# A change to a kernel

A Trainium2 kernel in raw Bass. Each change is traced through the code before it is run; then its result is given, and at the end why.

## The inputs

From the reference program:

~~~python
D_MODEL = 2048
BATCH = 1
SEQ = 256
DEPTH = 1
MIX_WIDTH = D_MODEL
DIFF_WIDTH = MIX_WIDTH // 2
MLA_WIDTH = MIX_WIDTH - DIFF_WIDTH
DIFF_HEAD_DIM = 64
DIFF_V_DIM = 2 * DIFF_HEAD_DIM
DIFF_HEADS = DIFF_WIDTH // DIFF_V_DIM
DIFF_ROT_DIM = DIFF_HEAD_DIM // 4
ROPE_THETA = 500000.0
LAMBDA_INIT_STD = 0.1
MLA_V_DIM = 128
MLA_HEADS = MLA_WIDTH // MLA_V_DIM
MLA_NOPE_DIM = 128
MLA_ROPE_DIM = 64
MLA_ROPE_THETA = 10000.0
Q_LORA_RANK = D_MODEL // 4
KV_LORA_RANK = D_MODEL // 8
D_FF = 4 * D_MODEL
Q_BLOCK = 128
NORM_EPS = 1e-6
N_MOD = 6
DIFF_Q_COLS = DIFF_HEADS * 2 * DIFF_HEAD_DIM
DIFF_K_COLS = DIFF_HEADS * 2 * DIFF_HEAD_DIM
DIFF_V_COLS = DIFF_HEADS * DIFF_V_DIM
IN_COLS = DIFF_Q_COLS + DIFF_K_COLS + DIFF_V_COLS + Q_LORA_RANK + KV_LORA_RANK + MLA_ROPE_DIM
HEAD_DIM = 128
MOBA_HEADS = 8
MOBA_BLOCK = 256
MOBA_TOPK = 3
DSA_HEADS = 8
IDX_HEADS = 16
IDX_DIM = 64
DSA_TOPK_MAX = 256
D_FF_2 = 4 * D_MODEL
ROPE_THETA_2 = 10000.0
Q_CHUNK = 32
RMS_EPS = 1e-6
def setup_inputs(seed=0):
    out = dict(first_inputs(seed))
    for name, value in second_inputs(seed + 1).items():
        if name != "x":
            out[name + "_2"] = value
    return out
def setup_inputs(seed=0):
    import zlib
    import numpy as np
    out = dict(_drawn_inputs(seed))
    spreads = {}
    factors = {'g_norm_mix': 5.476,
     'lambda_q1': 3.966,
     'lambda_k1': 5.527,
     'lambda_q2': 8.0,
     'lambda_k2': 8.0,
     'g_diff_sub': 4.765,
     'g_q_a': 8.0,
     'g_kv_a': 6.742,
     'g_norm_ffn': 2.827,
     'g_pre_mix_2': 2.905,
     'g_post_mix_2': 16.339,
     'g_pre_ffn_2': 49.662,
     'g_post_ffn_2': 89.151}
    for name, (base, spread) in spreads.items():
        noise = np.random.default_rng([zlib.crc32(name.encode()), seed]).standard_normal(out[name].shape)
        drawn = base * np.exp(spread * noise) if base else spread * noise
        out[name] = __import__('jax').numpy.asarray(drawn.astype(out[name].dtype))
    for name, factor in factors.items():
        out[name] = (out[name] * factor).astype(out[name].dtype)
    return out
~~~

## The kernel

This version passes the check below. Parts that the changes do not touch are left out, as marked.

~~~python
from contextlib import ExitStack
import numpy as np
import concourse.bass as bass
from concourse import mybir
ALU = mybir.AluOpType
ACT = mybir.ActivationFunctionType
AX = mybir.AxisListType
F32 = mybir.dt.float32
F32R = mybir.dt.float32r
I32 = mybir.dt.int32
P = 128
D = 2048
S = 256
QT = S // P
KT = D // P
EPS = 1e-6
HEADS = 8
# ... lines 18 to 22 left out
LAMBDA_INIT = 0.2
# ... lines 24 to 30 left out
CK = 2
NC = 512
CHUNK = CK * NC
FULL, HALF = KT // CK, KT // CK // 2
RAW, SPLIT = 4, 4
MIDDLE = 4
START = 4
ADA = 2
# ... lines 39 to 45 left out
    first, chunk, group = {}, 0, 0
    for name, groups, chunks in phases:
        first[name] = (chunk, group)
        chunk, group = chunk + chunks, group + groups
    first["end"] = (chunk, group)
    return first
def constants():
    def turn(dim, half, width=P):
# ... lines 54 to 79 left out
    at, n = {}, 0
    for name, m in parts:
        at[name] = (n, n + m.shape[1])
# ... lines 83 to 97 left out
def build(nc, A, out, at):
# ... lines 99 to 108 left out
    with ctx:
        def sb(name, shape, dt=F32):
            return ctx.enter_context(nc.sbuf_tensor(name, shape, dt))
        def sem(name):
            return ctx.enter_context(nc.semaphore(name))
        xT = sb("xT", [P, KT, S])
        acts = sb("acts", [P, KT, 2 * S], F32R)
# ... lines 116 to 120 left out
        consts = sb("consts_sb", [P, at["inv_d"][1]])
        vecs = sb("vecs", [P, VECS])
        mods = sb("mods", [P, 2 * N_MOD * KT])
        silu = sb("silu", [P, 3 * KT])
# ... lines 125 to 130 stand in the diff
        work = sb("work", [P, 7, 4 * S])
        with nc.sbuf_tensor("proj", [P, 56, S], F32) as proj:
            pass
        y = sb("y", [P, KT, S])
        f_acts = sb("f_acts", [P, KT, 2 * S], F32R)
        ps = ctx.enter_context(nc.psum_tensor("ps", [P, 8, 512], F32))
# ... lines 137 to 139 left out
        ident, ones = const("ident"), const("ones")
# ... lines 141 to 143 left out
        v_st = work[:, 2, :].rearrange("p (t n) -> p t n", n=NC)
        scores = [work[:, 3 + t, :].rearrange("p (j n) -> p j n", n=S) for t in range(QT)]
        pT = work[:, 5:7, :].rearrange("p t (j n) -> p t j n", n=S)
        ada_acc = lambda a: work[:, 2 * a:2 * a + 2, :].rearrange("p a n -> p (a n)")
# ... lines 148 to 153 stand in the diff
        pos_i = cross[0:1, 0, :].bitcast(I32)
        pos_f = cross[0:1, 1, :]
        pos = work[:, 4, 0:S]
        ang = [work[:, 4, (1 + k) * S:(2 + k) * S] for k in range(3)]
        norm_tmp = proj[:, 32:48, :]
        sq_sum, sq_piece = proj[:, 48:52, :], [proj[:, 52:56, :], cross]
        start_ring = [proj[:, 16 + 8 * k:24 + 8 * k, :].rearrange("p t n -> p (t n)") for k in range(START)]
        DQ, DK, DV, QL, KL, KPE, VM, QN, QR, KN = 0, 8, 16, 24, 28, 52, 24, 32, 40, 44
        MQ, MK, MV, SQ, SK, SV, QI = 0, 8, 16, 24, 32, 40, 48
# ... lines 163 to 168 stand in the diff
        ada_landed = [sem(f"ada_landed{i}") for i in range(ADA)]
        hi_ready, lo_ready, weights_used = sem("hi_ready"), sem("lo_ready"), sem("weights_used")
        group_out = sem("group_out")
        squared, ff_hi, gate_exp, gate_plus, gated = (sem(n) for n in ("squared", "ff_hi", "gate_exp", "gate_plus", "gated"))
        relued = sem("relued")
        y_summed = sem("y_summed")
        ada_used, acc_cleared, seg_reduced, mod_ready = (sem(n) for n in ("ada_used", "acc_cleared", "seg_reduced", "mod_ready"))
        vecs_turned, vecs_ready, silu_exp, silu_ready = (sem(n) for n in ("vecs_turned", "vecs_ready", "silu_exp", "silu_ready"))
        lam_exp_in, lam_exp, lam_row, lam_spread, lam_ready = (sem(n) for n in ("lam_exp_in", "lam_exp", "lam_row", "lam_spread", "lam_ready"))
        pos_ready, pos_spread, pos_copied, pool_step, angle_ready, sin_ready = (
            sem(n) for n in ("pos_ready", "pos_spread", "pos_copied", "pool_step", "angle_ready", "sin_ready"))
        x_turned, x_ready = sem("x_turned"), sem("x_ready")
        dve_link = sem("dve_link")
        sq_ready, sq_added, sum_ready, sum_spread, normed, n_hi, acts_ready, cols_ready = (
            sem(n) for n in ("sq_ready", "sq_added", "sum_ready", "sum_spread", "normed", "n_hi", "acts_ready", "cols_ready"))
        mean_ready, root_taken = sem("mean_ready"), sem("root_taken")
        x_updated = sem("x_updated")
        turned, rope_step, roped, staged, q_staged, scored, masked, row_max, neg_max, exp_done, inv_sum, second_scaled, probs_ready = (
# ... lines 187 to 193 stand in the diff
        y_turned, y_copied = sem("y_turned"), sem("y_copied")
        PARTS = {first[p][0] + c: k for p, k in (("kvlat", 2), ("qb", 4), ("ki2", 2)) for c in range(FULL)}
        def landed(n):
# ... lines 197 to 210 left out
        split0, count = {}, 0
# ... lines 212 to 219 left out
        def _(sp):
            n_consts = 0
            def load(dst, src):
                sp.dma_start(dst, src).then_inc(consts_landed, 16)
# ... lines 224 to 258 left out
            def loop(phase, w, col, pairs, per=FULL):
                n0 = first[phase][0]
                with sp.Fori(0, pairs) as i:
                    groups(n0, i * (2 * per), w, i * (2 * NC) + col, per)
# ... lines 263 to 281 left out
            loop("out1", tiled["w_out"], 0, 2)
# ... lines 283 to 292 left out
            groups(first["v2a"][0], 0, w, 4 * NC, FULL)
# ... lines 294 to 296 left out
            for c in range(FULL):
                n = first["ki2"][0] + c
                rows = w[:, CK * c:CK * c + CK, 14 * NC:14 * NC + 80]
                chunk(n, 0, (slot(n, 144)[:, :, IDX_DIM:144], rows), (slot(n, 144)[:, :, 0:IDX_DIM], rows[:, :, 0:IDX_DIM]))
            loop("gates", w, 14 * NC + 80, 4)
            loop("moba", tiled["w_moba_out_2"], 0, 2, HALF)
# ... lines 303 to 312 stand in the diff
            step = [0]
            def segment(n0, w, seg):
                half = D // ADA
# ... lines 316 to 324 left out
            def link(ins):
                step[0] += 1
                ins.then_inc(pool_step, 1)
                pool.wait_ge(pool_step, step[0])
# ... lines 329 to 336 left out
            for k, inv in enumerate(("inv_m", "inv_d")):
                link(nc.gpsimd.tensor_scalar(ang[0], pos, const(inv), None, ALU.mult))
                for s, lead in enumerate((0.25, 0.0)):
# ... lines 340 to 343 left out
                    src = ang[0]
                    for c in (c1, c2, c3):
                        link(nc.gpsimd.tensor_scalar(ang[2], ang[1], -c, None, ALU.mult))
                        link(nc.gpsimd.tensor_tensor(a, src, ang[2], ALU.add))
                        src = a
# ... lines 349 to 356 left out
        def _(act):
            def split_chunk(n, d=0):
                if n >= END:
                    return
                act.wait_ge(raw_landed[n % RAW], landed(n) + d * (16 // RAW))
                if n >= SPLIT:
                    act.wait_ge(weights_used, n - SPLIT + 1 + d)
                nc.scalar.activation(hi[n % SPLIT][:, :], raw[n % RAW][:, :], ACT.Copy).then_inc(hi_ready, 1)
            def group(n, g, per=FULL, d=0, dg=0, kind="plain", up=0, dup=0, tile=None):
                for c in range(per):
                    split_chunk(n + c + SPLIT, d)
                if kind == "up":
                    act.wait_ge(acts_ready, split0["ffn" if up < 4 * QUARTERS else "preffn"] + 4)
                    act.wait_ge(squared, up + 1 + dup)
                    nc.scalar.activation(f_acts[:, tile, 0:S], cross[:, :, :], ACT.Copy).then_inc(ff_hi, 1)
                if kind == "gate":
                    act.wait_ge(weights_used, n + per + d)
                    act.wait_ge(group_out, g + dg)
                    nc.scalar.activation(cross[:, :, :], out_banks(g), ACT.Exp, scale=-1.0).then_inc(gate_exp, 1)
# ... lines 376 to 381 left out
            def loop(phase, pairs, per=FULL, kind="plain"):
                n0, g0 = first[phase]
                with act.Fori(0, pairs) as i:
                    for u in range(2):
                        group(n0 + u * per, g0 + u, per, i * (2 * per), i * 2, kind=kind)
            def squared_groups(phase, name, src, g1=0):
                n0, g0 = first[phase]
                for q in range(4):
                    group(n0 + FULL * (g1 + q), g0 + g1 + q)
                    act.wait_ge(group_out, g0 + g1 + q + 1)
                    square(name, q, src)
            roots = [0]
            def root(dst, mean):
                roots[0] += 1
                act.wait_ge(mean_ready, roots[0])
                nc.scalar.activation(dst, mean, ACT.Sqrt).then_inc(root_taken, 1)
# ... lines 398 to 439 left out
            act.wait_ge(acts_ready, split0["qlat"] + 1)
            act.wait_ge(group_out, first["qb"][1])
# ... lines 442 to 450 left out
            act.wait_ge(group_out, first["out1"][1])
            def attention(kind, q0, v0):
                it0, its = KINDS[kind]
                per = 2 if kind == "diff" else 4
                with act.Fori(it0 + 1, it0 + 1 + its) as step:
                    i = step - (it0 + 1)
                    act.wait_ge(group_out, first["out1" if kind in ("diff", "mla") else "gates"][1])
# ... lines 458 to 468 left out
                    for t in range(QT):
                        act.wait_ge(p_turned, i * 2 + (2 * it0 + t + 1))
                        nc.scalar.activation(pT[:, :, 0:per, t * P:(t + 1) * P],
                                             ps[:, 4 + 2 * t:6 + 2 * t, :].rearrange("p k (j n) -> p k j n", n=P)[:, :, 0:per, :],
                                             ACT.Copy).then_inc(pT_ready, 1)
                    act.wait_ge(group_out, first["out1" if kind in ("diff", "mla") else "gates"][1])
                    act.wait_ge(pv_done, step)
                    nc.scalar.activation(proj[:, bass.ds(i * per + q0, per), :],
                                         ps[:, 4:4 + per // 2, :].rearrange("p b (j n) -> p (b j) n", n=S), ACT.Copy).then_inc(o_stored, 1)
# ... lines 478 to 492 stand in the diff
            act.wait_ge(mod_ready, 5)
            norm_split("ffn", shift=3)
            def feed_forward(phase, up0, name, src):
# ... lines 496 to 511 left out
            for q in range(4):
                act.wait_ge(x_updated, q + 1)
# ... lines 514 to 526 left out
            act.wait_ge(group_out, first["gates"][1])
# ... lines 528 to 537 left out
            act.wait_ge(weights_used, first["moba"][0])
# ... lines 539 to 542 left out
            act.wait_ge(group_out, first["o2"][1])
            for q in range(4):
                nc.scalar.activation(acts[:, 4 * q:4 * q + 4, 0:S], proj[:, GA + 4 * q:GA + 4 * q + 4, :], ACT.Copy).then_inc(o_hi, 1)
            squared_groups("o2", "post", y)
            norm_root()
            for q in range(4):
                act.wait_ge(x_updated, 4 + q + 1)
                square("preffn", q, xT)
            norm_root()
            act.wait_ge(mod_ready, 11)
# ... lines 553 to 562 stand in the diff
            V = nc.vector
            def link(ins):
                links[0] += 1
                ins.then_inc(dve_link, 1)
                dve.wait_ge(dve_link, links[0])
            def split_chunk(n, d=0):
                if n >= END:
                    return
                dve.wait_ge(hi_ready, n + 1 + d)
                V.tensor_tensor(lo[n % SPLIT][:, :], raw[n % RAW][:, :], hi[n % SPLIT][:, :].bitcast(F32), ALU.subtract)\
                    .then_inc(lo_ready, 1)
            def start_ada(u, n, d=None):
                acc = ada_acc(n // KT)
# ... lines 576 to 582 left out
                V.scalar_tensor_tensor(acc, start_ring[u], col, acc, ALU.mult, ALU.add).then_inc(ada_used, ADA)
            def ada(u, n, place, d=0, dcol=None):
# ... lines 585 to 589 left out
                V.scalar_tensor_tensor(part, ada_ring[u][:, :].unsqueeze(1), col, part, ALU.mult, ALU.add).then_inc(ada_used, 1)
            def clear(k, acc, reduced=0):
                if reduced:
                    dve.wait_ge(seg_reduced, reduced)
                V.memset(ada_acc(acc), 0.0).then_inc(acc_cleared, 1)
                dve.wait_ge(acc_cleared, k + 1)
            def finish(seg):
                dve.wait_ge(seg_reduced, seg + 1)
                b = VEC["b_ada"] + seg * KT
                V.tensor_tensor(mods[:, seg * KT:(seg + 1) * KT], ps[:, 5 + seg % 3, 0:KT], vecs[:, b:b + KT], ALU.add).then_inc(mod_ready, 1)
            def group(n, g, per=FULL, d=0, dg=0, tiles=4, adas=(), out=None, middle=None):
                halves = ADA * len(adas)
                for c in range(per):
                    split_chunk(n + c + SPLIT, d)
                    for h in range(c * halves // per, (c + 1) * halves // per):
                        ada(h % ADA, *adas[h // ADA])
                    if middle is not None and c == MIDDLE:
                        middle()
                dve.wait_ge(weights_used, n + per + d)
                out(out_banks(g, tiles))
            def plain(dst):
                def run(left):
                    V.tensor_copy(dst, left).then_inc(group_out, 1)
                return run
            def values(dst):
                def run(left):
                    V.tensor_copy(dst, left.rearrange("p (t j) n -> p t (j n)", t=QT)).then_inc(group_out, 1)
                return run
            def residual(tiles, gate):
                def run(left):
                    for j, tile in enumerate(tiles):
                        last = V.scalar_tensor_tensor(xT[:, tile, :], left[:, j, :], mod(gate, tile), xT[:, tile, :], ALU.mult, ALU.add)
                    last.then_inc(group_out, 1)
                return run
            def up(tile, k, dk):
                def run(left):
                    V.tensor_scalar(cross[:, :, :], left, 0.0, None, ALU.max).then_inc(relued, 1)
                    dve.wait_ge(relued, k + 1 + dk)
                    V.tensor_tensor(cross[:, :, :], cross[:, :, :], left, ALU.mult).then_inc(squared, 1)
                    dve.wait_ge(ff_hi, k + 1 + dk)
                    V.tensor_tensor(f_acts[:, tile, S:2 * S], cross[:, :, :], f_acts[:, tile, 0:S].bitcast(F32), ALU.subtract)\
                        .then_inc(group_out, 1)
                return run
            def down(tile):
                def run(left):
                    V.tensor_tensor(y[:, tile, :], y[:, tile, :], left, ALU.add).then_inc(group_out, 1)
                return run
            def gates(tile, k, dk):
                def run(left):
# ... lines 639 to 641 left out
                    V.reciprocal(proj[:, tile, :], cross[:, :, :]).then_inc(group_out, 1)
                return run
            def times_gate(tile):
                def run(left):
                    V.tensor_tensor(proj[:, tile, :], proj[:, tile, :], left, ALU.mult).then_inc(group_out, 1)
                return run
            def add_gated(tile, other, k, dk):
                def run(left):
                    dve.wait_ge(group_out, first["dsa"][1] + k + dk)
                    V.tensor_tensor(cross[:, :, :], proj[:, other, :], left, ALU.mult).then_inc(gated, 1)
# ... lines 652 to 662 stand in the diff
            def add_squares(name, q):
                dve.wait_ge(sq_ready, piece0[name] + q + 1)
                if q:
# ... lines 666 to 671 left out
            def root(name):
                dve.wait_ge(sum_spread, norm_at[name] + 1)
                inverse_root(ps[:, 4, 0:S], 1.0 / (norm_tiles[name] * P), rstd, rstd2, root_tmp)
            roots = [0]
            def inverse_root(total, share, dst, mean, tmp):
                roots[0] += 1
                V.tensor_scalar(mean, total, share, EPS, ALU.mult, ALU.add).then_inc(mean_ready, 1)
                dve.wait_ge(root_taken, roots[0])
                link(V.reciprocal(dst, dst))
                dve.wait_ge(mean_ready, roots[0])
                link(V.scalar_tensor_tensor(tmp, mean, -0.5, dst, ALU.mult, ALU.mult))
                link(V.tensor_tensor(tmp, tmp, dst, ALU.mult))
                link(V.scalar_tensor_tensor(dst, tmp, 1.5, dst, ALU.add, ALU.mult))
            def norm_split(name, src, scale, shift, tile0=0):
                tiles, p0 = norm_tiles[name], split0[name]
                pieces = [(4 * q, min(4 * q + 4, tiles)) for q in range(-(-tiles // 4))]
                def low(q):
# ... lines 689 to 697 left out
                    last.then_inc(acts_ready, 1)
# ... lines 699 to 705 left out
            vec = lambda name, t: vecs[:, VEC[name] + t:VEC[name] + t + 1]
# ... lines 707 to 714 left out
            def rope(x, cos, sin):
# ... lines 716 to 719 left out
                V.tensor_tensor(cross[:, 0:n, :], rot, spread(sin, n), ALU.mult).then_inc(rope_step, 1)
                V.tensor_tensor(x, x, spread(cos, n), ALU.mult).then_inc(rope_step, 1)
# ... lines 722 to 727 left out
            V.tensor_copy(vecs[:, :], ps[:, 0, 0:VECS]).then_inc(vecs_ready, 1)
# ... lines 729 to 739 left out
            V.tensor_scalar(lam_work[0:1, 133:134], lam_work[0:1, 132:133], -LAMBDA_INIT, None, ALU.add).then_inc(lam_row, 1)
            dve.wait_ge(pos_spread, 1)
            V.tensor_copy(pos, ps[:, 1, 0:S]).then_inc(pos_copied, 1)
            dve.wait_ge(lam_spread, 1)
            V.tensor_copy(neg_lam[:, :], ps[:, 2, 0:1]).then_inc(lam_ready, 1)
# ... lines 745 to 748 left out
            for s in range(2):
                with dve.Fori(0, KT // START - (s == 0)) as i:
                    for u in range(START):
                        start_ada(u, KT * s + START * (s == 0) + u, i)
                if s == 0:
                    for q in range(4):
# ... lines 755 to 767 stand in the diff
                      middle=g and (lambda: rope(proj[:, DQ + 4 * g - 4:DQ + 4 * g, :], cos_d, sin_d)) or None)
            n0, g0 = first["v1"]
            m = 3 * KT
            for u in range(2):
                group(n0 + FULL * u, g0 + u, adas=[(m + 4 * u + k, 2, 0) for k in range(4)], out=values(vtok(DV)[:, :, u * NC:(u + 1) * NC]),
                      middle=None if u else lambda: rope(proj[:, DK + 4:DK + 8, :], cos_d, sin_d))
            group(*first["qlat"], adas=[(m + 8 + k, 2, 0) for k in range(4)], out=plain(proj[:, QL:QL + 4, :]))
            def kv_latent(left):
                V.tensor_copy(proj[:, KL:KL + 2, :], left[:, 0:2, :])
                V.tensor_copy(proj[:, KPE, :], left[:, 2, :]).then_inc(group_out, 1)
# ... lines 778 to 785 left out
            for u in range(4):
                def q_heads(left, u=u):
                    V.tensor_copy(proj[:, QN + 2 * u:QN + 2 * u + 2, :], left[:, 0:2, :])
                    V.tensor_copy(proj[:, QR + u, :], left[:, 2, :]).then_inc(group_out, 1)
# ... lines 790 to 797 left out
            def attention(kind, q0, second0=None, mask=None):
                it0, its = KINDS[kind]
                per = 2 if kind == "diff" else 4
                with dve.Fori(0, its) as i:
                    if second0 is not None:
                        V.tensor_copy(second_st[:, 0:2, :], proj[:, bass.ds(i * 2 + second0, 2), :])
                    V.tensor_copy(q_st[:, 0:per, :], proj[:, bass.ds(i * per + q0, per), :]).then_inc(q_staged, 1)
                    it = i * 2
                    for t in range(QT):
# ... lines 807 to 809 left out
                        if mask is not None:
                            V.tensor_tensor(scores[t], s, spread(mask[t], 4), ALU.add).then_inc(masked, 1)
                            dve.wait_ge(masked, it + (at_t - 2 * KINDS["moba"][0]))
# ... lines 813 to 815 left out
                        V.tensor_scalar(small[:, t, 1, :], small[:, t, 0, :], -SCALE[kind], None, ALU.mult).then_inc(neg_max, 1)
                    for t in range(QT):
# ... lines 818 to 825 left out
                        else:
                            dve.wait_ge(inv_sum, i * 4 + (2 * t + 1))
                            V.tensor_scalar(small[:, t, 3, :], small[:, t, 0, :], neg_lam[:, 0:1], None, ALU.mult).then_inc(inv_sum, 1)
# ... lines 829 to 833 left out
                            for j in (0, 1):
                                last = V.scalar_tensor_tensor(scores[t][:, j, :], scores[t][:, j, :], small[:, t, 0, j:j + 1],
                                                              scores[t][:, j + 2, :], ALU.mult, ALU.add)
                            last.then_inc(probs_ready, 1)
# ... lines 838 to 857 stand in the diff
            for q in range(4):
                group(n0 + FULL * q, g0 + q, adas=[(4 * KT + 4 * q + k, 0, 0) for k in range(4)], out=residual(range(4 * q, 4 * q + 4), 2))
                if q > 0:
# ... lines 861 to 875 left out
            def squared_groups(phase, name, g1, adas, out):
                n0, g0 = first[phase]
                for q in range(4):
                    group(n0 + FULL * (g1 + q), g0 + g1 + q, adas=adas(q), out=out(q))
                    if q > 0:
                        add_squares(name, q - 1)
                total(name, 3)
            dve.wait_ge(acts_ready, split0["ffn"] + 4)
# ... lines 884 to 923 left out
            def rotated_groups(phase, phase_v, q0, v0):
                n0, g0 = first[phase]
                for g in range(4):
                    group(n0 + FULL * g, g0 + g, out=plain(proj[:, q0 + 4 * g:q0 + 4 * g + 4, :]),
                          middle=g and (lambda: rope(proj[:, q0 + 4 * g - 4:q0 + 4 * g, :], cos128, sin128)) or None)
                n0, g0 = first[phase_v]
                for u in range(2):
                    group(n0 + FULL * u, g0 + u, out=values(vtok(v0)[:, :, u * NC:(u + 1) * NC]),
                          middle=None if u else lambda: rope(proj[:, q0 + 12:q0 + 16, :], cos128, sin128))
            rotated_groups("qk2a", "v2a", MQ, MV)
            rotated_groups("qk2b", "v2b", SQ, SV)
            n0, g0 = first["qi2"]
            for u in range(2):
                group(n0 + FULL * u, g0 + u, out=plain(proj[:, QI + 4 * u:QI + 4 * u + 4, :]),
                      middle=(lambda: rope(proj[:, QI:QI + 4, :], cos64, sin64)) if u else None)
# ... lines 939 to 945 left out
            V.tensor_copy(wi[:, :, :], ps[:, 7, 0:QT * IDX_HEADS].rearrange("p (t h) -> p t h", t=QT)).then_inc(wi_copied, 1)
            dve.wait_ge(wi_copied, 1)
            dve.wait_ge(group_out, first["gates"][1])
# ... lines 949 to 952 left out
            dve.wait_ge(o_stored, KINDS["dsa"][0])
            for t in range(QT):
                link(V.tensor_scalar(index[t], causal[t], NEG_INDEX / NEG, None, ALU.mult))
            for b in range(8):
                t, h0 = b // 4, 4 * (b % 4)
                dve.wait_ge(ix_relu, b + 1)
                for j in range(4):
# ... lines 960 to 962 left out
                    V.scalar_tensor_tensor(index[t], [q_st, second_st][b % 2][:, j, :], wi[:, t, h:h + 1], index[t],
                                           ALU.mult, ALU.add).then_inc(ix_summed, 1)
# ... lines 965 to 980 left out
            dve.wait_ge(group_out, first["gates"][1])
            n0, g0 = first["gates"]
            for half, tile0 in enumerate((GA, GB)):
                with dve.Fori(0, 2) as i:
                    for u in range(2):
# ... lines 986 to 1001 stand in the diff
                root(name)
                for q in range(4):
                    tile = slice(4 * q, 4 * q + 4)
# ... lines 1005 to 1007 left out
                    V.tensor_tensor(xT[:, tile, :], xT[:, tile, :], y[:, tile, :], ALU.add).then_inc(x_updated, 1)
# ... lines 1009 to 1017 left out
            dve.wait_ge(acts_ready, split0["preffn"] + 4)
# ... lines 1019 to 1030 left out
        def _(pe):
            M = nc.tensor.matmul
            def free(g, dg=0):
                if g >= 2:
                    pe.wait_ge(group_out, g - 1 + dg)
            def product(h, l, right, out, start, stop):
# ... lines 1037 to 1051 stand in the diff
                    for t in range(CK):
                        k = CK * c + t
                        for j, at in enumerate(places):
                            js = slice(j * P, min((j + 1) * P, width))
                            last = product(h[:, t, js], l[:, t, js], src[:, tile0 + k, :], out[0:js.stop - js.start, at, :],
                                           k == 0 and at % 2 == 0, k == CK * per - 1 and (at % 2 == 1 or at + 1 not in places))
# ... lines 1058 to 1063 stand in the diff
                    M(out(t), xh, hw, start=start, stop=False)
                    M(out(t), xh, lw, start=False, stop=False)
                    last = M(out(t), xl, hw, start=False, stop=stop)
                return last
# ... lines 1068 to 1080 left out
            def loop(phase, pairs, per=FULL, tile0=0, fresh=None):
                n0, g0 = first[phase]
                with pe.Fori(0, pairs) as i:
                    for u in range(2):
                        group(n0 + u * per, g0 + u, per, i * (2 * per), i * 2, tile0=tile0, fresh=fresh if u == 0 else None)
            turns = [0]
            def turn(matrix, x, g):
# ... lines 1088 to 1091 left out
                pe.wait_ge(group_out, g + 1)
# ... lines 1093 to 1096 left out
            def reduce_segment(seg, acc):
                pe.wait_ge(ada_used, ADA * KT * (seg + 1))
                if seg >= 3:
                    pe.wait_ge(mod_ready, seg - 2)
                for t in range(KT):
                    last = M(ps[:, 5 + seg % 3, t:t + 1], ada_acc(acc)[:, t * P:(t + 1) * P], ones[:, 0:1], start=True, stop=True)
                last.then_inc(seg_reduced, 1)
# ... lines 1104 to 1121 left out
            M(ps[:, 1, 0:S], ones[0:1, :], pos_f, start=True, stop=True).then_inc(pos_spread, 1)
            pe.wait_ge(lam_row, 1)
            M(ps[:, 2, 0:1], ones[0:1, :], lam_work[0:1, 133:134], start=True, stop=True).then_inc(lam_spread, 1)
# ... lines 1125 to 1131 left out
                        last = nc.tensor.transpose(ps[:, 4 * t + q, j * P:(j + 1) * P], xtok()[:, t, (4 * q + j) * P:(4 * q + j + 1) * P], ident)
                    last.then_inc(x_turned, 1)
            pe.wait_ge(x_ready, 4 * QT)
            spread_sum("mix")
# ... lines 1136 to 1142 stand in the diff
                value_group(n0 + FULL * u, g0 + u, None if u else lambda: turn("turn_diff", proj[:, DK + 4:DK + 8, :], g0 - 1))
            group(*first["qlat"])
# ... lines 1145 to 1154 stand in the diff
                group(n0 + 2 * u, g0 + u, 2, width=384, places=(0, 1, 2))
            n0, g0 = first["kvb"]
            turn("turn64", proj[:, KPE:KPE + 1, :], first["qb"][1] - 1)
            for u in range(2):
                if u == 1:
                    turn("turn64", proj[:, QR:QR + 4, :], g0 - 1)
                pe.wait_ge(group_out, g0 + 2 * u)
# ... lines 1162 to 1173 left out
            pe.wait_ge(group_out, first["out1"][1])
            def attention(kind, q0, k0):
                it0, its = KINDS[kind]
                per = 2 if kind == "diff" else 4
                with pe.Fori(0, its) as i:
# ... lines 1179 to 1202 left out
                    for j in range(per):
                        for kt in range(QT):
                            last = M(ps[:, 4 + j // 2, (j % 2) * S:(j % 2 + 1) * S], v_st[:, kt, j * P:(j + 1) * P], pT[:, kt, j, :],
                                     start=(kt == 0), stop=(kt == QT - 1))
# ... lines 1207 to 1219 stand in the diff
                with pe.Fori(0, 2) as i:
                    for u in range(2):
                        group(n0 + FULL * u, g0 + u, FULL, dq * (8 * FULL) + i * (2 * FULL), dq * 8 + i * 2, fresh=fresh if u == 0 else None)
# ... lines 1223 to 1233 stand in the diff
                quarter(n0 + 8 * FULL * e, g0 + 8 * e, 0)
            feed_forward("ff1", "ffn")
            spread_sum("final")
# ... lines 1237 to 1239 left out
            def rotated_groups(phase, phase_v, q0, fresh=None):
                n0, g0 = first[phase]
                for g in range(4):
                    group(n0 + FULL * g, g0 + g, fresh=fresh if g == 0 else None,
                          middle=g and (lambda: turn("turn128", proj[:, q0 + 4 * g - 4:q0 + 4 * g, :], g0 + g - 1)) or None)
# ... lines 1245 to 1251 stand in the diff
                group(n0 + FULL * u, g0 + u, middle=(lambda: turn("turn64", proj[:, QI:QI + 4, :], g0)) if u else None)
            n0, g0 = first["ki2"]
            group(n0, g0, width=P + IDX_HEADS, places=(0, 2), middle=lambda: turn("turn64", proj[:, QI + 4:QI + 8, :], g0 - 1))
# ... lines 1255 to 1270 left out
                             start=True, stop=True)
                last.then_inc(ix_scored, 1)
            pe.wait_ge(ix_relu, 8)
# ... lines 1274 to 1284 stand in the diff
            spread_sum("preffn")
# ... lines 1286 to 1294 stand in the diff
_INS = ["x", "c", "positions", "w_ada", "b_ada", "g_norm_mix", "w_in", "lambda_q1", "lambda_k1", "lambda_q2", "lambda_k2",
        "g_diff_sub", "g_q_a", "w_q_b", "g_kv_a", "w_kv_b", "w_out", "g_norm_ffn", "w_ff1", "w_ff2", "g_final", "c_2",
        "w_ada_2", "b_ada_2", "g_pre_mix_2", "g_post_mix_2", "w_in_2", "w_moba_out_2", "w_dsa_out_2", "w_o_2",
        "g_pre_ffn_2", "g_post_ffn_2", "w_ff1_2", "w_ff2_2"]
def kernel(**inputs):
# ... lines 1300 to 1303 left out
    table, at = constants()
# ... lines 1305 to 1313 left out
~~~

## The check

Each version is built for the chip and then run in the instruction-level simulator with its race detector on. The run must end, and the outputs must be finite and agree with the reference within bounds. A version can fail by a data race, a semaphore race, a deadlock, NaN or inf, wrong values, a read of memory that it has not written, or a refusal by the build. The simulator fills memory that was never written with NaN and refuses most reads of bytes that still belong to an earlier tile.

## Change 1, to the kernel above

~~~diff
--- before.py
+++ after.py
@@ -125,6 +125,7 @@
         cols = sb("cols", [P, 8, KT])
         small = sb("small", [P, 2, 4, 4])
         neg_lam = sb("neg_lam", [P, 1])
+        gain = sb("gain", [P, 1])
         tables = sb("tables", [P, 4, S])
         wi = sb("wi", [P, QT, IDX_HEADS])
         top8 = sb("top8", [P, QT, 8])
@@ -148,6 +149,7 @@
         rstd = work[:, 6, 0:S]
         rstd2 = work[:, 6, S:2 * S]
         root_tmp = work[:, 6, 2 * S:3 * S]
+        head_root, head_mean, head_tmp = (work[:, 6, k * HEADS * QT:(k + 1) * HEADS * QT] for k in range(3))
         vec_rows = work[:, 5, 0:512].rearrange("p (k n) -> p k n", n=P)
         lam_rows = work[:, 5, 512:768]
         lam_work = work[:, 5, 768:1024]
@@ -163,6 +165,7 @@
         GA, GB = 8, 32
         vtok = lambda tile: proj[:, tile:tile + 8, :].rearrange("p (t a) n -> p t (a n)", t=QT)
         xtok = lambda: proj[:, 0:16, :].rearrange("p (t a) n -> p t (a n)", t=QT)
+        out_tok = proj[:, 16:32, :].rearrange("p (t a) n -> p t (a n)", t=QT)
         consts_landed, x_landed, out_stored = sem("consts_landed"), sem("x_landed"), sem("out_stored")
         raw_landed = [sem(f"raw_landed{i}") for i in range(RAW)]
         start_landed = [sem(f"start_landed{i}") for i in range(START)]
@@ -187,7 +190,8 @@
             sem(n) for n in ("turned", "rope_step", "roped", "staged", "q_staged", "scored", "masked", "row_max", "neg_max", "exp_done",
                              "inv_sum", "second_scaled", "probs_ready"))
         p_turned, pT_ready, pv_done, o_stored = (sem(n) for n in ("p_turned", "pT_ready", "pv_done", "o_stored"))
-        dn_sq, dn_sum, dn_normed, dn_hi = (sem(n) for n in ("dn_sq", "dn_sum", "dn_normed", "dn_hi"))
+        dn_sq, dn_sum, dn_diagonal, dn_spread, dn_normed, dn_hi = (
+            sem(n) for n in ("dn_sq", "dn_sum", "dn_diagonal", "dn_spread", "dn_normed", "dn_hi"))
         o_hi, o_split = sem("o_hi"), sem("o_split")
         wi_turned, wi_copied, ix_scored, ix_relu, ix_summed, ix_masked = (
             sem(n) for n in ("wi_turned", "wi_copied", "ix_scored", "ix_relu", "ix_summed", "ix_masked"))
@@ -303,10 +307,11 @@
             loop("dsa", tiled["w_dsa_out_2"], 0, 2, HALF)
             loop("o2", tiled["w_o_2"], 0, 2)
             feed_forward("ff2", tiled["w_ff1_2"], tiled["w_ff2_2"])
-            for t in range(QT):
-                sp.wait_ge(y_copied, 4 * t + 4)
-                sp.dma_start(out[0, t * P:(t + 1) * P, :], xtok()[:, t, :]).then_inc(out_stored, 16)
-            sp.wait_ge(out_stored, 16 * QT)
+            for q in range(4):
+                sp.wait_ge(y_copied, QT * (q + 1))
+                sp.dma_start(out[0][:, q * NC:(q + 1) * NC].rearrange("(t p) n -> p t n", p=P), out_tok[:, :, q * NC:(q + 1) * NC])\
+                    .then_inc(out_stored, 16)
+            sp.wait_ge(out_stored, 16 * 4)
         N_CONSTS = 16 * (1 + sum(len(r) for r in VEC_ROWS) + 4 + 1)
         @block.gpsimd
         def _(pool):
@@ -478,15 +483,18 @@
             act.wait_ge(mod_ready, 4)
             attention("diff", DQ, DV)
             act.wait_ge(o_stored, 4)
-            nc.scalar.activation(work[:, 0:2, :], proj[:, DQ:DQ + 8, :], ACT.Square).then_inc(dn_sq, 1)
-            root(work[:, 2:4, :], work[:, 0:2, :])
-            act.wait_ge(dn_normed, 1)
-            nc.scalar.activation(acts[:, 0:8, 0:S], work[:, 2:4, :], ACT.Copy).then_inc(dn_hi, 1)
+            for h in range(2):
+                nc.scalar.activation(work[:, h, :], proj[:, DQ + 4 * h:DQ + 4 * h + 4, :], ACT.Square).then_inc(dn_sq, 1)
+            root(head_root, head_mean)
+            for h in range(2):
+                act.wait_ge(dn_normed, h + 1)
+                nc.scalar.activation(acts[:, 4 * h:4 * h + 4, 0:S], work[:, 4 + h, :].rearrange("p (j n) -> p j n", n=S), ACT.Copy).then_inc(dn_hi, 1)
             act.wait_ge(o_split, 1)
             attention("mla", QN, VM)
             def split_o(tile, src, m):
                 act.wait_ge(o_stored, m)
-                nc.scalar.activation(acts[:, tile:tile + 8, 0:S], src, ACT.Copy).then_inc(o_hi, 1)
+                for h in range(0, 8, 4):
+                    nc.scalar.activation(acts[:, tile + h:tile + h + 4, 0:S], src[:, h:h + 4, :], ACT.Copy).then_inc(o_hi, 1)
             split_o(8, proj[:, QN:QN + 8, :], 6)
             squared_groups("out1", "ffn", xT)
             norm_root()
@@ -553,10 +561,10 @@
             norm_split("preffn", shift=9)
             feed_forward("ff2", 4 * QUARTERS, "postffn", y)
             norm_root()
-            for t in range(QT):
-                for q in range(4):
-                    act.wait_ge(y_turned, 4 * t + q + 1)
-                    nc.scalar.activation(xtok()[:, t, q * 512:(q + 1) * 512], ps[:, 4 * t + q, :], ACT.Copy).then_inc(y_copied, 1)
+            for q in range(4):
+                for t in range(QT):
+                    act.wait_ge(y_turned, QT * q + t + 1)
+                    nc.scalar.activation(out_tok[:, t, q * 512:(q + 1) * 512], ps[:, 4 * t + q, :], ACT.Copy).then_inc(y_copied, 1)
         @block.vector
         def _(dve):
             links = [0]
@@ -652,11 +660,11 @@
                     dve.wait_ge(gated, k + 1 + dk)
                     V.tensor_tensor(proj[:, tile, :], proj[:, tile, :], cross[:, :, :], ALU.add).then_inc(group_out, 1)
                 return run
-            def loop(phase, pairs, out, per=FULL, n_ada=0, m0=0, acc=0):
+            def loop(phase, pairs, out, per=FULL, n_ada=0, m0=0, place=0):
                 n0, g0 = first[phase]
                 with dve.Fori(0, pairs) as i:
                     for u in range(2):
-                        adas = [(m0 + u * n_ada + k, acc, i * (2 * n_ada)) for k in range(n_ada)]
+                        adas = [(m0 + u * n_ada + k, place, i * (2 * n_ada), i * (2 * n_ada)) for k in range(n_ada)]
                         group(n0 + u * per, g0 + u, per, i * (2 * per), i * 2, adas=adas, out=out(i, u))
             def spread(v, n):
                 return v.unsqueeze(1).to_broadcast([P, n, v.shape[1]])
@@ -755,13 +763,13 @@
                         add_squares("mix", q)
                     root("mix")
                     finish(0)
+            clear(2, 0, 1)
+            for n in range(SPLIT):
+                split_chunk(n)
             finish(1)
             dve.wait_ge(mod_ready, 2)
             norm_split("mix", xT, scale_cols(0, "g_norm_mix", 1), lambda t: mod(0, t))
-            clear(2, 0, 2)
             clear(3, 1, 2)
-            for n in range(SPLIT):
-                split_chunk(n)
             dve.wait_ge(sin_ready, 1)
             for g in range(4):
                 group(FULL * g, g, adas=[(2 * KT + 4 * g + k, 0, 0) for k in range(4)], out=plain(proj[:, DQ + 4 * g:DQ + 4 * g + 4, :]),
@@ -838,20 +846,29 @@
             dve.wait_ge(lam_ready, 1)
             dve.wait_ge(group_out, first["out1"][1])
             attention("diff", DQ, DK)
-            flat_o = proj[:, DQ:DQ + 8, :].rearrange("p j n -> p (j n)")
-            half = [work[:, 2 * k:2 * k + 2, :].rearrange("p a n -> p (a n)") for k in range(3)]
             dve.wait_ge(dn_sum, 1)
-            inverse_root(ps[:, 0:4, :].rearrange("p b n -> p (b n)"), 1.0 / P, half[1], half[0], half[2])
-            link(V.tensor_tensor(half[1], half[1], flat_o, ALU.mult))
-            V.tensor_scalar(half[1], half[1], vec("g_diff_sub", 0), 1.0 - LAMBDA_INIT, ALU.mult, ALU.mult).then_inc(dn_normed, 1)
-            dve.wait_ge(dn_hi, 1)
-            V.tensor_tensor(acts[:, 0:8, S:2 * S], work[:, 2:4, :], acts[:, 0:8, 0:S].bitcast(F32), ALU.subtract).then_inc(o_split, 1)
+            inverse_root(ps[:, 0, 0:HEADS * QT], 1.0 / P, head_root, head_mean, head_tmp)
+            for h in range(2):
+                n = HEADS * QT // 2
+                V.tensor_tensor(work[:, 2 + h, :].rearrange("p (c n) -> p c n", n=P), ident.unsqueeze(1).to_broadcast([P, n, P]),
+                                head_root[:, h * n:(h + 1) * n].unsqueeze(2).to_broadcast([P, n, P]), ALU.mult).then_inc(dn_diagonal, 1)
+            link(V.tensor_scalar(gain[:, :], vec("g_diff_sub", 0), 1.0 - LAMBDA_INIT, None, ALU.mult))
+            for h in range(2):
+                dve.wait_ge(dn_spread, h + 1)
+                V.scalar_tensor_tensor(work[:, 4 + h, :], proj[:, DQ + 4 * h:DQ + 4 * h + 4, :].rearrange("p j n -> p (j n)"), gain[:, 0:1],
+                                       ps[:, 1 + 2 * h:3 + 2 * h, :].rearrange("p b n -> p (b n)"), ALU.mult, ALU.mult).then_inc(dn_normed, 1)
+            for h in range(2):
+                dve.wait_ge(dn_hi, h + 1)
+                last = V.tensor_tensor(acts[:, 4 * h:4 * h + 4, S:2 * S], work[:, 4 + h, :].rearrange("p (j n) -> p j n", n=S),
+                                       acts[:, 4 * h:4 * h + 4, 0:S].bitcast(F32), ALU.subtract)
+            last.then_inc(o_split, 1)
             dve.wait_ge(o_split, 1)
             attention("mla", QN, QR)
             def split_o(tile, src, k):
-                dve.wait_ge(o_hi, k + 1)
-                V.tensor_tensor(acts[:, tile:tile + src.shape[1], S:2 * S], src, acts[:, tile:tile + src.shape[1], 0:S].bitcast(F32), ALU.subtract)\
-                    .then_inc(o_split, 1)
+                for h in range(0, src.shape[1], 4):
+                    dve.wait_ge(o_hi, k + h // 4 + 1)
+                    V.tensor_tensor(acts[:, tile + h:tile + h + 4, S:2 * S], src[:, h:h + 4, :],
+                                    acts[:, tile + h:tile + h + 4, 0:S].bitcast(F32), ALU.subtract).then_inc(o_split, 1)
             split_o(8, proj[:, QN:QN + 8, :], 0)
             clear(4, 0)
             n0, g0 = first["out1"]
@@ -986,16 +1003,17 @@
                         v = 4 * half + u
                         group(n0 + v * FULL, g0 + v, FULL, i * (2 * FULL), i * 2, out=gates(bass.ds(i * 8 + (tile0 + 4 * u), 4), v, i * 2),
                               adas=[(9 * KT + 2 * v + k, 0, i * 4, i * 4) for k in range(2)])
-            split_o(0, proj[:, MQ:MQ + 8, :], 1)
-            split_o(8, proj[:, SQ:SQ + 8, :], 2)
-            loop("moba", 2, lambda i, u: times_gate(bass.ds(i * 8 + (GA + 4 * u), 4)), HALF)
+            split_o(0, proj[:, MQ:MQ + 8, :], 2)
+            split_o(8, proj[:, SQ:SQ + 8, :], 4)
+            loop("moba", 2, lambda i, u: times_gate(bass.ds(i * 8 + (GA + 4 * u), 4)), HALF, 1, 10 * KT, 4)
             dve.wait_ge(group_out, first["dsa"][1])
-            loop("dsa", 2, lambda i, u: add_gated(bass.ds(i * 8 + (GA + 4 * u), 4), bass.ds(i * 8 + (GB + 4 * u), 4), u, i * 2), HALF)
+            loop("dsa", 2, lambda i, u: add_gated(bass.ds(i * 8 + (GA + 4 * u), 4), bass.ds(i * 8 + (GB + 4 * u), 4), u, i * 2), HALF,
+                 1, 10 * KT + 4, 4)
             dve.wait_ge(group_out, first["o2"][1])
             for q in range(4):
-                split_o(4 * q, proj[:, GA + 4 * q:GA + 4 * q + 4, :], 3 + q)
-            dve.wait_ge(o_split, 8)
-            squared_groups("o2", "post", 0, lambda q: [(10 * KT + 4 * q + k, 4, 0) for k in range(4)],
+                split_o(4 * q, proj[:, GA + 4 * q:GA + 4 * q + 4, :], 6 + q)
+            dve.wait_ge(o_split, 11)
+            squared_groups("o2", "post", 0, lambda q: [(10 * KT + 8 + 2 * q + k, 4, 0) for k in range(2)],
                            lambda q: plain(y[:, 4 * q:4 * q + 4, :]))
             def post(name, g, seg, k, after=lambda q: None):
                 link(V.tensor_tensor(cols[:, k, :], mods[:, seg * KT:(seg + 1) * KT], vecs[:, VEC[g]:VEC[g] + KT], ALU.mult))
@@ -1037,15 +1055,13 @@
                 M(out, h, right[:, 0:S], start=start, stop=False)
                 M(out, h, right[:, S:2 * S], start=False, stop=False)
                 return M(out, l, right[:, 0:S], start=False, stop=stop)
-            def group(n, g, per=FULL, d=0, dg=0, src=acts, tile0=0, width=NC, places=(0, 1, 2, 3), fresh=None, late=None, middle=None):
+            def group(n, g, per=FULL, d=0, dg=0, src=acts, tile0=0, width=NC, places=(0, 1, 2, 3), fresh=None, middle=None):
                 free(g, dg)
                 out = out_banks(g)
                 for c in range(per):
                     slot = (n + c) % SPLIT
-                    if fresh is not None and CK * c % 4 == 0:
-                        pe.wait_ge(acts_ready, fresh + CK * c // 4 + 1)
-                    if late is not None and CK * c == KT - 4:
-                        pe.wait_ge(group_out, late)
+                    if fresh and CK * c in fresh:
+                        pe.wait_ge(*fresh[CK * c])
                     pe.wait_ge(lo_ready, n + c + 1 + d)
                     h = hi[slot][:, 0:CK * width].rearrange("p (t n) -> p t n", n=width)
                     l = lo[slot][:, 0:CK * width].rearrange("p (t n) -> p t n", n=width)
@@ -1058,6 +1074,8 @@
                     last.then_inc(weights_used, 1)
                     if middle is not None and c == MIDDLE:
                         middle()
+            def normed_pieces(name):
+                return {4 * q: (acts_ready, split0[name] + q + 1) for q in range(4)}
             def value_product(out, k, hw, lw, start, stop):
                 for t in range(QT):
                     xh, xl = acts[:, k, t * P:(t + 1) * P], acts[:, k, S + t * P:S + (t + 1) * P]
@@ -1136,7 +1154,7 @@
             for s in range(2):
                 reduce_segment(s, s)
             for g in range(4):
-                group(FULL * g, g, fresh=0 if g == 0 else None,
+                group(FULL * g, g, fresh=normed_pieces("mix") if g == 0 else None,
                       middle=g and (lambda: turn("turn_diff", proj[:, DQ + 4 * g - 4:DQ + 4 * g, :], g - 1)) or None)
             n0, g0 = first["v1"]
             for u in range(2):
@@ -1145,10 +1163,10 @@
             n0, g0 = first["kvlat"]
             group(n0, g0, width=384, places=(0, 1, 2))
             spread_sum("qlat")
+            for s, acc in ((2, 0), (3, 1)):
+                reduce_segment(s, acc)
             pe.wait_ge(acts_ready, split0["qlat"] + 1)
             spread_sum("kvlat")
-            for s, acc in ((2, 0), (3, 1)):
-                reduce_segment(s, acc)
             pe.wait_ge(acts_ready, split0["kvlat"] + 1)
             n0, g0 = first["qb"]
             for u in range(4):
@@ -1207,13 +1225,19 @@
                     last.then_inc(pv_done, 1)
                     pe.wait_ge(o_stored, i + (it0 + 1))
             attention("diff", DQ, DK)
-            pe.wait_ge(dn_sq, 1)
-            for b in range(4):
-                last = M(ps[:, b, :], ones, work[:, b // 2, (b % 2) * 512:(b % 2 + 1) * 512], start=True, stop=True)
+            for h in range(2):
+                pe.wait_ge(dn_sq, h + 1)
+                for c in range(HEADS * QT // 2):
+                    at = h * HEADS * QT // 2 + c
+                    last = M(ps[:, 0, at:at + 1], work[:, h, c * P:(c + 1) * P], ones[:, 0:1], start=True, stop=True)
             last.then_inc(dn_sum, 1)
+            for h in range(2):
+                pe.wait_ge(dn_diagonal, h + 1)
+                for b in range(2):
+                    last = M(ps[:, 1 + 2 * h + b, :], ones, work[:, 2 + h, b * 512:(b + 1) * 512], start=True, stop=True)
+                last.then_inc(dn_spread, 1)
             attention("mla", QN, KN)
-            pe.wait_ge(o_split, 2)
-            loop("out1", 2)
+            loop("out1", 2, fresh={0: (o_split, 1), 8: (o_split, 2), 12: (o_split, 3)})
             spread_sum("ffn")
             reduce_segment(4, 0)
             def quarter(n0, g0, dq, fresh=None, last=False):
@@ -1223,11 +1247,11 @@
                 with pe.Fori(0, 2) as i:
                     for u in range(2):
                         group(n0 + (4 + u) * FULL, g0 + 4 + u, FULL, dq * (8 * FULL) + i * (2 * FULL), dq * 8 + i * 2, src=f_acts,
-                              late=dq * 8 + (g0 + 4) if u == 0 else None)
+                              fresh={KT - 4: (group_out, dq * 8 + (g0 + 4))} if u == 0 else None)
             def feed_forward(phase, name):
                 n0, g0 = first[phase]
                 with pe.Fori(0, QUARTERS - 1) as q:
-                    quarter(n0, g0, q, split0[name])
+                    quarter(n0, g0, q, normed_pieces(name))
                 if phase == "ff1":
                     reduce_segment(5, 0)
                 e = QUARTERS - 1
@@ -1245,7 +1269,7 @@
                 n1, g1 = first[phase_v]
                 for u in range(2):
                     value_group(n1 + FULL * u, g1 + u, None if u else lambda: turn("turn128", proj[:, q0 + 12:q0 + 16, :], g1 - 1))
-            rotated_groups("qk2a", "v2a", MQ, split0["premix"])
+            rotated_groups("qk2a", "v2a", MQ, normed_pieces("premix"))
             rotated_groups("qk2b", "v2b", SQ)
             n0, g0 = first["qi2"]
             for u in range(2):
@@ -1274,11 +1298,9 @@
             attention("dsa", SQ, SK)
             pe.wait_ge(o_stored, 10)
             loop("gates", 4)
-            pe.wait_ge(o_split, 4)
-            loop("moba", 2, HALF)
-            loop("dsa", 2, HALF, 8)
-            pe.wait_ge(o_split, 8)
-            loop("o2", 2)
+            loop("moba", 2, HALF, fresh={0: (o_split, 4), 4: (o_split, 5)})
+            loop("dsa", 2, HALF, 8, fresh={0: (o_split, 6), 4: (o_split, 7)})
+            loop("o2", 2, fresh={4 * q: (o_split, 8 + q) for q in range(4)})
             spread_sum("post")
             for s, acc in ((9, 0), (10, 2)):
                 reduce_segment(s, acc)
@@ -1286,9 +1308,9 @@
             feed_forward("ff2", "preffn")
             spread_sum("postffn")
             reduce_segment(11, 0)
-            pe.wait_ge(x_updated, 12)
-            for t in range(QT):
-                for q in range(4):
+            for q in range(4):
+                pe.wait_ge(x_updated, 8 + q + 1)
+                for t in range(QT):
                     for j in range(4):
                         last = nc.tensor.transpose(ps[:, 4 * t + q, j * P:(j + 1) * P], xT[:, 4 * q + j, t * P:(t + 1) * P], ident)
                     last.then_inc(y_turned, 1)
~~~

### Trace

1. The hunks in order.
 - Buffers: `gain` [P,1] is new. `head_root, head_mean, head_tmp` are work row 6, columns 0:16, 16:32, 32:48. `out_tok` is proj tiles 16:32. Semaphores `dn_diagonal` and `dn_spread` are new.
 - SP stores the output in four column quarters, not two token halves.
 - ACT: the diff-head norm goes in halves, `split_o` increments `o_hi` twice, and the final copies run q-outer.
 - DVE: `loop` takes `place`. `clear(2, 0, 1)` and the first four `split_chunk` calls move ahead of `finish(1)`. The head norm is rewritten, `split_o` goes in fours, and moba/dsa carry ada pieces.
 - PE: `fresh` becomes a dict and `late` is folded into it. `reduce_segment` 2 and 3 move ahead of the qlat wait. The head-norm matmuls change, the `o_split` waits move into groups, and the final transposes run q-outer.

2. `out_tok`. The block `with nc.sbuf_tensor("proj", ...)` closes before `y` and `f_acts` are made, so the printed order suggests that `y` (16 tiles) lies on proj 0:16 and `f_acts` (32 tiles' worth) on 16:48. Can ACT overwrite bytes still being read? DVE still reads `y` for later quarters, but `out_tok` sits at 16:32. The last readers of `f_acts` are PE's ff2 groups, which precede `y_turned` on PE, and the Trainium skill's TensorE page says matmuls complete in program order. The earlier ACT/DVE writers of `f_acts` precede those groups. No overlap is live.

3. Final counts. PE: q=0 waits `x_updated` 9, q=3 waits 12; banks are `4 * t + q`, so q=0 takes banks 0 and 4. Bank 4 held the norm total; DVE reads it in `inverse_root`, ahead of `x_updated` 9. Segment 11 reduces into bank 5+2=7, used by t=1, q=3; `post` consumes those mods before updating x. `y_turned` after (q,t) is 2q+t+1, and ACT waits `QT * q + t + 1`: 1, 2, ..., 8. SP waits `y_copied` 2, 4, 6, 8 and finally 64 on `out_stored`. Both DMA patterns are [128, 2, 512] with partitions leading. The quarter just copied and the next transpose lie in different banks.

4. Head norm, sums. ACT squares tiles DQ..DQ+3 into row 0 and the next four into row 1 after `o_stored` 4. PE waits `dn_sq` 1, then 2, and writes columns h*8+c of bank 0: 0..7, then 8..15. Stationary is a 128-token chunk and moving is `ones[:,0:1]`, so token n's sum lands on partition n. Each start=True clears bits, not data, and nothing accumulates across columns, so earlier columns survive. PE is past every diff `o_stored`, so bank 0 is free.

5. Head norm, root. DVE writes `head_mean` into row 6, formerly pT. Is pT still being read? `dn_sum` follows PE's pv matmuls, so no. ACT's `root(head_root, head_mean)` and DVE's `inverse_root` each advance their counter by one, as the replaced pair did. The closing `link` finishes `head_root` before it is read.

6. Head norm, spread. The diagonal gives out[p,c,n] = ident[p,n]·root[p,8h+c] in row 2+h. Rows 2 and 3 were V and scores, whose PE reads are over. The ones matmul places root[n,c] on all partitions: h=0 fills banks 1 and 2, h=1 banks 3 and 4. Columns within b are chunks 4b..4b+3, matching the flat order of four proj tiles. DVE reads banks 1–2 while PE may write 3–4, with no bank shared. `gain` is written under `link` before use. The `scalar_tensor_tensor` has one PSUM tensor input, which is legal for VectorE. It writes rows 4 and 5, clear of row 6.

7. Could PE start mla scores while DVE reads banks 1–4? PE has no explicit `o_split` wait there. DVE reuses q_st only after `wait_ge(o_split, 1)`, and `q_staged` follows it. PE's matching wait is in left-out lines that this diff does not change; the old code read banks 0–3 under the same arrangement. ACT also waits `o_split` 1 before staging, which follows `dn_spread` 2 and `dn_hi` 2 through DVE. Rows 0–5 are therefore released.

8. `o_hi` and `o_split` by hand. Diff: `o_split` 1. mla: DVE waits `o_hi` 1, 2 and gives 2, 3. MQ: k=2 waits 3, 4 and gives 4, 5. SQ: k=4 waits 5, 6 and gives 6, 7. o2: k=6+q waits 7..10 and gives 8..11; ACT's o2 loop gives four `o_hi`, total 10. PE out1: tile 0 waits 1, tile 8 waits 2, tile 12 waits 3. moba: 4 and 5. dsa with tile0=8: 6 and 7 at k=0 and 4. o2: 8..11. Keys 0, 4, 8, 12 are all multiples of CK, so each is reached. u=1 has no waits but follows u=0 on PE. Only one engine increments each semaphore.

9. ada for segment 10. moba n: 160, 161, 162, 163; dsa: 164..167; o2: 168..175. That makes sixteen, each once and in order. With per=4, halves=2: c=1 runs h=0 and c=3 runs h=1. `place` 4 is work rows 4:6, which `reduce_segment(10, 2)` reads. Is it cleared before moba now? Printed lines from the gates wait to the old o2 use hold no clear, so the clear the old code needed stands earlier than gates. Gates accumulate at place 0, and moba/dsa outputs touch proj and cross only.

10. `clear(2, 0, 1)`: seg_reduced 1 means segment 0's matmuls have read ada_acc(0), rows 0:2. Segment 1 uses acc 1, rows 2:4, whose clear still waits 2. `acc_cleared` reaches 3 then 4 as before.

11. Early `split_chunk`: DVE waits `hi_ready` 1..4 before `norm_split("mix")`. If ACT made these only after its own mix split, which depends on DVE, both would stop. ACT's lines there are left out. The printed conditions for n<4 need only `raw_landed`, so no cycle can be shown.

12. Reductions 2 and 3 now precede PE's qlat wait. They need `ada_used` 96 and 128, and `mod_ready` 1. Printed adas reach offset 11 of segment 3 in qlat; the last four belong with kvlat in left-out lines, and that group's PE work is already issued. Banks 7 and 5 differ from bank 4, whose wait before `spread_sum("kvlat")` remains. The last rope before them ended in v1's first group, covered by kvlat's `free`.

13. `normed_pieces` gives {0,4,8,12} with split0+1..4, equal to the old formula. The `late` case becomes key 12 on `group_out`, the same count.

14. The printed counts, banks and rows all agree. The riskiest new access is the DVE read of banks 1–4 against PE's mla scores, closed by `q_staged` following `o_split` 1. The residual doubt is the early `split_chunk`, which unseen ACT order decides. The forecast is a pass.

Verdict before the run: it passes the check (chance of passing: 83 in 100).

### Result

The version passed the check.

## Why change 1 passed

A near version failed with a data race:

~~~text
RaceCondition: Single-core race (core 0)
WRITE(proj) without proper synchronization with prior op WRITE(y) which is DVE instruction #2058, but this WRITE is only synchronized with DVE instructions through #2052.
Prior Instruction I-8801 : DVE TensorScalarPtr out=[dt.float32@y_set+2048:[[4096, 128], [1, 256]]] in=[dt.float32@y_set+2048:[[4096, 128], [1, 256]], dt.float32@cols_set+88:[[128, 128], [1, 1]], dt.float32@work_set+6144:[[7168, 128], [1, 256]]] op0=AluOpType.mult reverse0=False op1=AluOpType.mult reverse1=False apply_transpose=False is_tensor_scalar_addr=False is_scalar_tensor_tensor=True is_tensor_tensor_scan=False negate_second_output=False 
[cut]
~~~

From that version to this one:

~~~diff
--- before.py
+++ after.py
@@ -166,4 +166,5 @@
         vtok = lambda tile: proj[:, tile:tile + 8, :].rearrange("p (t a) n -> p t (a n)", t=QT)
         xtok = lambda: proj[:, 0:16, :].rearrange("p (t a) n -> p t (a n)", t=QT)
+        out_tok = proj[:, 16:32, :].rearrange("p (t a) n -> p t (a n)", t=QT)
         consts_landed, x_landed, out_stored = sem("consts_landed"), sem("x_landed"), sem("out_stored")
         raw_landed = [sem(f"raw_landed{i}") for i in range(RAW)]
@@ -309,5 +310,5 @@
             for q in range(4):
                 sp.wait_ge(y_copied, QT * (q + 1))
-                sp.dma_start(out[0][:, q * NC:(q + 1) * NC].rearrange("(t p) n -> p t n", p=P), xtok()[:, :, q * NC:(q + 1) * NC])\
+                sp.dma_start(out[0][:, q * NC:(q + 1) * NC].rearrange("(t p) n -> p t n", p=P), out_tok[:, :, q * NC:(q + 1) * NC])\
                     .then_inc(out_stored, 16)
             sp.wait_ge(out_stored, 16 * 4)
@@ -564,5 +565,5 @@
                 for t in range(QT):
                     act.wait_ge(y_turned, QT * q + t + 1)
-                    nc.scalar.activation(xtok()[:, t, q * 512:(q + 1) * 512], ps[:, 4 * t + q, :], ACT.Copy).then_inc(y_copied, 1)
+                    nc.scalar.activation(out_tok[:, t, q * 512:(q + 1) * 512], ps[:, 4 * t + q, :], ACT.Copy).then_inc(y_copied, 1)
         @block.vector
         def _(dve):
~~~

The fragile place is the new output staging. Before the change PE waited `x_updated` 12 before any transpose, so all of `y` was finished when ACT wrote `xtok()`. Now PE waits `x_updated, 8 + q + 1`, so ACT copies quarter 0 while DVE still works on later quarters.

The near version still copied into `xtok()`, proj tiles 0:16. Its message sets a write named `proj` against DVE's write at `y_set+2048`, element 2048 = 8·256, so `y` tile 8, the first of quarter q=2. ACT was ordered only through #2052, the prior write is #2058. The message names no ACT instruction; likely it is `t=1, q=0`, whose 512 columns are proj tiles 8 and 9.

`out_tok = proj[:, 16:32, :]` keeps it right. The message shows that `proj` and `y` overlap; the printed order suggests `y` on tiles 0:16 and `f_acts` on 16:48. PE's last reads of `f_acts` precede the transposes on PE, and the Trainium skill's TensorE page says matmuls complete in program order, so `y_turned` releases those bytes. The deciding rule comes from the message: a write must be synchronized with another engine's prior write to the same bytes. Behaviour on a chip: not run.

The trace in hindsight. The forecast was right. Step 2 decided it: it put `y` on proj 0:16, saw DVE still at work on it for later quarters, and closed the point by `out_tok` sitting at 16:32; step 3 recounted the waits 9 to 12 and 1 to 8 correctly. Steps 7, 9, 11 and 12 rested partly on left-out lines: PE's wait before the mla scores, the clear of the third accumulator, ACT's order before the early `split_chunk`, and the last `adas` of segment 3. The pass settles these for the simulator: no deadlock from the early split and no race reported on those banks.

To carry over. When a final wait for all pieces becomes one wait per piece, check that the staging buffer does not share bytes with an array that the engine still writes for later pieces, aliases under another name included.
